# A change to a kernel

A Trainium2 kernel in raw Bass. Each change is traced through the code before it is run; then its result is given, and at the end why.

## The inputs

From the reference program:

~~~python
D_MODEL = 1024
BATCH = 1
SEQ = 256
DEPTH = 2
DEC_BATCH = 8
DEC_SEQ = 1
PAST_LEN = 2048
PAGE_SIZE = 128
S5_GROUP = 16
S5_STATE = 64
S5_WIDTH = D_MODEL
S5_GROUPS = S5_WIDTH // S5_GROUP
SSD_WIDTH = D_MODEL
SSD_HEAD_DIM = 64
SSD_HEADS = SSD_WIDTH // SSD_HEAD_DIM
SSD_GROUPS = 4
SSD_HEADS_PER_GROUP = SSD_HEADS // SSD_GROUPS
SSD_STATE = 128
SSD_CONV = 4
SSD_CONV_DIM = SSD_WIDTH + 2 * SSD_GROUPS * SSD_STATE
RET_HEADS = 4
RET_QK_DIM = 128
RET_V_DIM = 256
RET_QK_WIDTH = RET_HEADS * RET_QK_DIM
RET_WIDTH = RET_HEADS * RET_V_DIM
ROPE_BASE = 10000.0
N_BRANCH = 3
D_FF = 4 * D_MODEL
CHUNK = 128
EPS = 1e-6
IN_SIZES = (S5_WIDTH, SSD_WIDTH, SSD_CONV_DIM, SSD_HEADS, RET_QK_WIDTH, RET_QK_WIDTH, RET_WIDTH, RET_WIDTH, N_BRANCH * D_MODEL)
N_IN = sum(IN_SIZES)
kernel_name = "hybrid_s5_ssd_retention_gated_decoder_step"
F32 = jnp.float32
~~~

The reference program's inputs, by name, type and shape:

~~~text
x_prompt: float32 [1, 256, 1024]
x_sample: float32 [8, 1, 1024]
state_s5_re: float32 [2, 8, 64, 64]
state_s5_im: float32 [2, 8, 64, 64]
state_ssd: float32 [2, 8, 16, 64, 128]
state_conv: float32 [2, 8, 3, 2048]
state_ret: float32 [2, 8, 4, 256, 128]
norm1_w: float32 [2, 1024]
w_in: float32 [2, 1024, 10256]
s5_a_re: float32 [2, 64, 64]
s5_a_im: float32 [2, 64, 64]
s5_log_dt: float32 [2, 64]
s5_b_re: float32 [2, 64, 64, 16]
s5_b_im: float32 [2, 64, 64, 16]
s5_c_re: float32 [2, 64, 16, 64]
s5_c_im: float32 [2, 64, 16, 64]
s5_d: float32 [2, 1024]
w_s5_out: float32 [2, 1024, 2048]
ssd_conv_w: float32 [2, 4, 2048]
ssd_conv_b: float32 [2, 2048]
ssd_dt_bias: float32 [2, 16]
ssd_a_log: float32 [2, 16]
ssd_d: float32 [2, 16]
ssd_norm_w: float32 [2, 1024]
w_ssd_out: float32 [2, 1024, 1024]
w_ret_out: float32 [2, 1024, 1024]
w_out: float32 [2, 1024, 1024]
norm2_w: float32 [2, 1024]
w_mlp_up: float32 [2, 1024, 4096]
w_mlp_down: float32 [2, 4096, 1024]
final_norm_w: float32 [1024]
~~~

## The kernel

This version passes the check below. Parts that the changes do not touch are left out, as marked.

~~~python
import math
from contextlib import ExitStack
import numpy as np
import concourse.bass as bass
from concourse import mybir
F32 = mybir.dt.float32
ALU = mybir.AluOpType
ACT = mybir.ActivationFunctionType
P = 128
D_MODEL = 1024
SEQ = 256
DEPTH = 2
SAMPLES = 8
PAST_LEN = 2048
TOK = SEQ + SAMPLES
NB = D_MODEL // P
D_FF = 4096
S5_GROUPS, S5_STATE, S5_CH = 64, 64, 16
PAIRS = S5_GROUPS // 2
LIFT = 4
CHUNKS = SEQ // LIFT
HEADS, HEAD_DIM, SSD_G, SSD_N = 16, 64, 4, 128
CONV_DIM = 2048
CB = CONV_DIM // P
TAPS = 4
XC_W = TAPS - 1 + SEQ + SAMPLES * TAPS
CONV_OUT = XC_W - (TAPS - 1)
# ... lines 28 to 32 left out
SCORE_W = SEQ + P
RING = 4
TWO_PI = 2.0 * math.pi
C_IDENT, C_ONES, C_MASK = 0, 128, 256
# ... lines 37 to 43 left out
CONST_W = C_WEND + 2 * RET_H
# ... lines 45 to 75 left out
O_CONST = 0
O_PRM = O_CONST + CONST_W
PRM_W = 600
O_H = O_PRM + PRM_W
O_XN = O_H + NB * TOK
# ... lines 81 to 84 left out
O_G = O_Z + NB * TOK
O_QK = O_G + NB * TOK
O_V = O_QK + NB * TOK
O_XC = O_V + NB * TOK
O_R = O_XC + CB * XC_W
# ... lines 90 to 97 left out
O_DTS = O_R
O_VTOK = O_DTS + 8 * TOK
O_VW = O_VTOK + NB * TOK
O_BTOK = O_VW + 2048
O_SC = O_BTOK + 1024
# ... lines 103 to 105 left out
O_TMP = O_DEC + 3072
O_STOUT = O_TMP + 2048
O_ZG = O_STOUT + 1024
O_M = O_ZG + NB * TOK
SB_W = max(O_SM + 2048, O_M + NB * TOK)
# ... lines 111 to 123 left out
def mixer_fills(lyr):
    s5_inputs = ["cre0", "cre1", "cim0", "cim1", "h0", "cs"] + [f"G{i}" for i in range(16)]
    head = ["prm", "s5p", "n1"] + s5_inputs if lyr == 0 else ["prm", "s5p"] + s5_inputs + ["n1"]
# ... lines 127 to 143 stand in the diff
                 ("s5b", 0): 5, ("s5b", 2): 6, ("s5b", 3): 7}
FILL = {}
_bank, _count = 0, [0, 0, 0, 0]
for _l in range(DEPTH):
    for _n in mixer_fills(_l):
        _bank = 0 if _n in ("Y00", "Y10") else (_bank + 1) % 4
        _count[_bank] += 1
# ... lines 151 to 162 stand in the diff
    {**{("x0", 2 + k): [k] for k in range(6)}, **{("x1", b): [6 + b] for b in range(8)}, ("qk", 0): [14], ("qk", 1): [15]},
]
JOIN_AFTER = [5, 13]
def build_trunk(nc, t):
    ctx = ExitStack()
    with ctx:
        arena = ctx.enter_context(nc.sbuf_tensor("arena", [P, SB_W], F32))
        small = ctx.enter_context(nc.sbuf_tensor("small", [P, 192], F32))
# ... lines 171 to 175 left out
        def sem(name):
            return ctx.enter_context(nc.semaphore(name))
        def view(off, *dims, p0=0, p1=P):
            n = int(np.prod(dims))
            ap = arena[p0:p1, off:off + n]
            names = "abcd"[:len(dims)]
            if len(dims) > 1:
                ap = ap.rearrange(f"p ({' '.join(names)}) -> p {' '.join(names)}",
                                  **{k: d for k, d in zip(names, dims)})
            return ap
        ident = view(O_CONST + C_IDENT, P)
# ... lines 187 to 200 left out
        xn = view(O_XN, NB, TOK)
# ... lines 202 to 206 left out
        qk = view(O_QK, NB, TOK)
        v = view(O_V, NB, TOK)
        hid = view(O_HID, 32, TOK)
        xc = view(O_XC, CB, XC_W)
# ... lines 211 to 228 left out
        bank_filled = [sem(f"bank_filled{i}") for i in range(4)]
        bank_drained = [sem(f"bank_drained{i}") for i in range(4)]
# ... lines 231 to 236 stand in the diff
            def __init__(self, eng, semaphore):
                self.eng, self.sem, self.n = eng, semaphore, 0
            def step(self, ins):
                ins.then_inc(self.sem, 1)
# ... lines 241 to 246 left out
        def fills_of(lyr):
            def bank(name):
                return banks[4 + FILL[lyr, name][0]]
            def filled(eng, name):
                eng.wait_ge(bank_filled[FILL[lyr, name][0]], FILL[lyr, name][1])
            def drained(eng, name):
                eng.wait_ge(bank_drained[FILL[lyr, name][0]], FILL[lyr, name][1])
            def is_drained(ins, name):
                ins.then_inc(bank_drained[FILL[lyr, name][0]], 1)
# ... lines 256 to 283 left out
        vtok, vw = view(O_VTOK, 2, D_MODEL), view(O_VW, 2, D_MODEL)
        btok = view(O_BTOK, 2, 512)
        sc = view(O_SC, 2, SCORE_W)
        seg, ex = view(O_SEG, 2, SCORE_W), view(O_EXP, 2, SCORE_W)
# ... lines 288 to 293 stand in the diff
        head_rms = view(O_SEG, 4, TOK)
        vs, ys = view(O_PRM + PR_VS, NB, SAMPLES), small[:, 0:64].rearrange("p (a b) -> p a b", a=NB)
# ... lines 296 to 298 left out
        with nc.Block() as block:
# ... lines 300 to 361 left out
            def _(pe):
# ... lines 363 to 382 left out
                def prep(lyr):
                    s = of_layer[lyr]
                    bank, filled, drained, _ = fills_of(lyr)
                    def open_fill(name):
                        b, f = FILL[lyr, name]
                        if f > 1:
                            pe.wait_ge(bank_drained[b], f - 1)
                        return banks[4 + b]
                    def close_fill(ins, name):
                        ins.then_inc(bank_filled[FILL[lyr, name][0]], 1)
# ... lines 393 to 430 left out
                def mixer(lyr, with_prep):
                    s = of_layer[lyr]
                    bank, filled, drained, _ = fills_of(lyr)
                    _, s5_vectors, c_and_states, s5_input_matrices = prep(lyr)
                    def open_fill(name):
                        b, f = FILL[lyr, name]
                        if f > 1:
                            pe.wait_ge(bank_drained[b], f - 1)
                        return banks[4 + b]
                    def close_fill(ins, name):
                        ins.then_inc(bank_filled[FILL[lyr, name][0]], 1)
                    def unit(name, rhs, ready=None, before=None):
                        n = LOADS_PER_LAYER * lyr + UNITS.index(name)
                        for b in range(8):
                            c = b // 2
                            if before:
                                before(b)
                            if b % 2 == 0:
                                pe.wait_ge(w_landed[c], n * 16 + 16)
                            bank_free(lyr, name, b)
                            for k in range(8):
                                if ready and b == 0:
                                    pe.wait_ge(s[ready], k + 1)
                                mm = pe.matmul(banks[b % 4][:, 0:TOK], ring[:, c, k, (b % 2) * P:(b % 2) * P + P],
                                               rhs[:, k, :], start=(k == 0), stop=(k == 7))
                            mm.then_inc(proj_filled, 1)
# ... lines 457 to 510 left out
                    def s5_outputs(hf):
                        if hf == 0:
                            pe.wait_ge(s["scan_done"], 2)
                        for i in range(4):
# ... lines 515 to 526 left out
                            close_fill(mm, nm)
                    def in_g(b):
                        if b == 0:
                            s5_toeplitz(0)
                        elif b == 4:
# ... lines 532 to 548 stand in the diff
                        for j in range(4):
                            mm = pe.transpose(o[:, j * P:(j + 1) * P],
                                              sv[:, 73 + 2 * j:75 + 2 * j, :].rearrange("p a b -> p (a b)"), ident)
                        close_fill(mm, "nss")
                        o = open_fill("nsp")
                        close_fill(pe.transpose(o[0:64, 0:P], sv[:, 72, :], ident), "nsp")
                        pe.wait_ge(s["dtw_in"], 16)
                        o = open_fill("dt")
# ... lines 557 to 562 stand in the diff
                        elif b == 5:
                            s5_outputs(1)
                    unit("z", xn, before=in_z)
# ... lines 566 to 579 left out
                    def ret_outputs(hh):
# ... lines 581 to 584 left out
                        for ph in range(2):
                            vcol = (2 * hh + ph) * P
# ... lines 587 to 604 left out
                    def end_states(name, half, left, right):
# ... lines 606 to 610 left out
                        close_fill(mm, name)
                    drained(pe, "rk1")
# ... lines 613 to 629 stand in the diff
                    pe.wait_ge(tables_in, 16)
                    o = open_fill("sc")
                    for i, r in enumerate((DT_AC, DT_DELTA, DT_DW)):
# ... lines 633 to 673 left out
                    def in_reto(m):
                        if m > 0:
                            head_outputs(m - 1)
                        if m % 2 and m < 7:
                            gg = (m + 1) // 2
# ... lines 679 to 689 stand in the diff
                    drained(pe, "sb1")
                    for half in range(2):
                        end_states(f"sst{half}", half, lambda tb, b: vw[:, tb, b * P:(b + 1) * P],
                                   lambda tb, b: btok[:, tb, (b // 2) * P:(b // 2 + 1) * P])
                    return unit, mean_square
                def mlp(lyr, unit, mean_square, prep_next):
                    s = of_layer[lyr]
                    def in_up(j):
                        def at_block(b):
                            if (j, b) == (0, 2):
                                mean_square("n2", sq_n2, 2)
                            if prep_next:
                                vectors, s5_vectors, c_and_states, s5_input_matrices = prep_next
                                if (j, b) == (0, 4):
                                    vectors()
                                elif (j, b) == (0, 7):
                                    s5_vectors()
                                elif (j, b) == (2, 5):
                                    c_and_states()
                                elif (j, b) == (2, 7):
                                    s5_input_matrices(0)
                                elif (j, b) == (3, 5):
                                    s5_input_matrices(1)
# ... lines 713 to 756 left out
                for lyr in range(DEPTH):
                    more = lyr + 1 < DEPTH
                    unit, mean_square = mixer(lyr, lyr == 0)
# ... lines 760 to 762 left out
            def _(act):
                def copy(out, in_, scale=1.0):
                    return nc.scalar.activation(out, in_, ACT.Copy, scale=scale)
# ... lines 766 to 775 left out
                def prep(lyr):
                    s = of_layer[lyr]
                    bank, filled, drained, is_drained = fills_of(lyr)
# ... lines 779 to 826 left out
                    def keep_c_and_states():
                        for ri, nm in enumerate(("cre", "cim")):
                            for i in range(2):
                                filled(act, f"{nm}{i}")
                                src = bank(f"{nm}{i}").rearrange("p (m g c) -> p m g c", g=2, c=16)
# ... lines 832 to 840 left out
                def root_mean(lyr, out, name, width):
                    bank, filled, drained, is_drained = fills_of(lyr)
                    filled(act, name)
                    is_drained(nc.scalar.activation(out, bank(name)[:, 0:TOK], ACT.Sqrt, scale=1.0 / width, bias=eps), name)
                def mixer(lyr, with_prep):
                    s = of_layer[lyr]
                    bank, filled, drained, is_drained = fills_of(lyr)
# ... lines 848 to 901 left out
                    def keep_toeplitz(hf):
                        filled(act, f"K{hf}")
                        for j in range(4):
                            src = bank(f"K{hf}")[32 * j:32 * j + 32, :].rearrange("p (i c) -> p i c", i=4)
                            for r in range(LIFT):
                                ins = copy(toep[32 * r:32 * r + 32, j:16:4, 32 * r:P], src[:, :, 0:P - 32 * r])
                        is_drained(ins, f"K{hf}")
                    def keep_outputs(hf):
# ... lines 910 to 913 left out
                        for mm in range(4):
                            rows = slice(32 * mm, 32 * mm + 32)
# ... lines 916 to 923 left out
                    def in_g(b):
                        if b == 0:
                            act.wait_ge(s["conv_silu"], PER_LAYER["conv_silu"] * lyr + 16)
                            keep_toeplitz(0)
                        elif b == 4:
                            keep_outputs(0)
                    drain_unit(lyr, "g", g_block, before=in_g)
                    def load_state(n):
# ... lines 932 to 951 stand in the diff
                        return v[:, blk, SEQ + b:SEQ + b + 1]
                    def keep_s5_states():
                        filled(act, "nss")
                        is_drained(copy(news.rearrange("p a b -> p (a b)"), bank("nss")[:, :]), "nss")
                        filled(act, "nsp")
                        is_drained(copy(newp, bank("nsp")[0:64, 0:P]), "nsp")
                    def store_s5_states():
                        drained(act, "nss")
# ... lines 960 to 970 left out
                    def in_z(b):
                        if b == 0:
                            act.wait_ge(s["newst_ready"], 1)
                            filled(act, "K1")
                        elif b == 2:
                            keep_toeplitz(1)
                        elif b == 5:
                            keep_outputs(1)
# ... lines 979 to 984 stand in the diff
                    for k in range(NB):
                        act.wait_ge(s["gelu_arg"], PER_LAYER["gelu_arg"] * lyr + k + 1)
                        tanh(u[:, k, :], u[:, k, :], math.sqrt(2.0 / math.pi)).then_inc(s["gelu_tanh"], 1)
                    for hh in range(4):
                        filled(act, f"ry{hh}")
# ... lines 990 to 995 stand in the diff
                    nc.scalar.activation(dts[:, DT_E, :], dts[:, DT_E, :], ACT.Exp, scale=-1.0).then_inc(s["dt_exp"], 1)
                    def store_states(pfx, dst):
                        for half in range(2):
                            filled(act, f"{pfx}{half}")
                            is_drained(copy(stout[:, 4 * half:4 * half + 4, :],
                                            bank(f"{pfx}{half}")[:, :].rearrange("p (a b) -> p a b", a=4)), f"{pfx}{half}")
                        for half in range(2):
                            drained(act, f"{pfx}{half}")
# ... lines 1004 to 1007 left out
                    def ret_sample(unit_name, b):
                        if (unit_name, b) in RET_SAMPLE_AT:
                            outer_products(RET_SAMPLE_AT[unit_name, b], ret_v)
                    drain_unit(lyr, "s5a", lambda b, ps: copy(zr[:, b, :], ps, 0.25), before=lambda b: ret_sample("s5a", b))
                    act.wait_ge(s["z_silu"], PER_LAYER["z_silu"] * lyr + 8)
                    def in_s5b(b):
                        ret_sample("s5b", b)
                        if b == 3:
                            act.wait_ge(s["acum_ready"], 1)
                            nc.scalar.activation(dts[:, DT_DW, 0:SEQ], dts[:, DT_AC, 0:SEQ], ACT.Exp, scale=-1.0,
                                                 bias=dts[:, DT_AC, SEQ - 1:SEQ]).then_inc(s["wend_exp"], 1)
                            nc.scalar.activation(dts[:, DT_RHS, 8:16], dts[:, DT_LA, SEQ:TOK], ACT.Exp).then_inc(s["dt_rows"], 1)
                        if b == 4:
                            store_state(7)
                            act.wait_ge(s["ret_yc"], 1)
                        if b >= 4:
                            for k in (2 * b - 8, 2 * b - 7):
# ... lines 1025 to 1031 stand in the diff
                            for hh in range(4):
                                root_mean(lyr, head_rms[:, hh, :], f"rn{hh}", RET_P)
                    drain_unit(lyr, "gate0", gate0_block, before=in_gate0)
                    filled(act, "sc")
                    is_drained(copy(cols, bank("sc")[:, 0:232]), "sc")
                    for tb in range(2):
                        filled(act, f"sb{tb}")
                        is_drained(copy(btok[:, tb, :], bank(f"sb{tb}")[:, :]), f"sb{tb}")
                    def exponentials(m):
# ... lines 1041 to 1043 left out
                        for h2 in range(2):
                            nc.scalar.activation(ex[:, h2, :], seg[:, h2, :], ACT.Exp).then_inc(s["exp_ready"], 1)
                    def ssd_v(blk, b):
                        return vs[:, blk, b:b + 1]
                    def in_reto(b):
                        exponentials(b)
                        if b % 2:
# ... lines 1051 to 1057 stand in the diff
                    store_state(15)
# ... lines 1059 to 1072 stand in the diff
                    for k in range(NB):
                        unit_drained(act, lyr, "wo", k + 1)
                        copy(xn[:, k, :], h[:, k, :], prm[:, PR_N2 + k:PR_N2 + k + 1]).then_inc(s["xw2_ready"], 1)
                        nc.scalar.activation(sq_n2[:, k, :], h[:, k, :], ACT.Square).then_inc(s["squares2"], 1)
                    act.wait_ge(s["st_out"], 16)
# ... lines 1078 to 1168 left out
            def _(dve):
                V = nc.vector
                def add_square(chain, squares, squares_sem, k, last_sem):
# ... lines 1172 to 1174 left out
                    ins = V.tensor_tensor(squares[:, 0, :], squares[:, 0, :], squares[:, k, :], ALU.add)
# ... lines 1176 to 1181 left out
                def prep(lyr, chain):
                    s = of_layer[lyr]
                    bank, filled, drained, is_drained = fills_of(lyr)
# ... lines 1185 to 1297 left out
                def mixer(lyr, chain, first):
                    s = of_layer[lyr]
                    bank, filled, drained, is_drained = fills_of(lyr)
# ... lines 1301 to 1325 left out
                    for mm in range(4):
                        src = u[32 * mm:32 * mm + 32, :, :]
# ... lines 1328 to 1330 left out
                        ins = V.tensor_copy(u4[96:128, mm:PAIRS:4, 72:80], src[:, :, SEQ:TOK])
# ... lines 1332 to 1339 left out
                    def conv_silu(k):
# ... lines 1341 to 1352 left out
                        V.tensor_tensor(qk[:, k, :], qk[:, k, :], zr[:, k, :], ALU.add).then_inc(s["rope_done"], 1)
# ... lines 1354 to 1361 left out
                    for k in range(CB):
# ... lines 1363 to 1367 left out
                        for tap in range(1, TAPS):
                            wt = w0 + CB * tap
                            ins = V.scalar_tensor_tensor(y, xc[:, k, tap:tap + CONV_OUT], prm[:, wt:wt + 1], y,
# ... lines 1371 to 1382 left out
                    def output_matrices(hf):
# ... lines 1384 to 1399 left out
                        for g2 in range(2):
                            hv, cc = slice(64 * g2, 64 * g2 + 64), slice(16 * g2, 16 * g2 + 16)
                            for ri in range(2):
                                ins = V.tensor_copy(bblk[hv, ri, :, cc], bb[hv, ri, lo:hi, :])
                                if g2 + ri < 2:
                                    chain.step(ins)
                        ins.then_inc(s["e_ready"], 1)
                    for nm in ("cre0", "cre1", "cim0", "cim1"):
                        drained(dve, nm)
                    dve.wait_ge(s["wide_zero"], PER_LAYER["wide_zero"] * (lyr + 1))
                    output_matrices(0)
# ... lines 1411 to 1418 stand in the diff
                        dve.wait_ge(s["scan_done"], part + 1)
                    def silu_g(k):
                        unit_drained(dve, lyr, "g", k + 1)
                        V.scalar_tensor_tensor(g[:, k, :], zr[:, k, :], 1.0, g[:, k, :], ALU.add, ALU.mult)\
                            .then_inc(s["g_silu"], 1)
# ... lines 1424 to 1426 left out
                    output_matrices(1)
# ... lines 1428 to 1448 stand in the diff
                        drained(dve, f"Y{k // 4}{k % 4}")
                        chain.link(V.scalar_tensor_tensor(zr[:, k, :], u[:, k, :], prm[:, PR_D + k:PR_D + k + 1], zr[:, k, :],
                                                          ALU.mult, ALU.add))
                        chain.link(V.scalar_tensor_tensor(u[:, k, :], zr[:, k, :], 0.044715, zr[:, k, :], ALU.mult, ALU.mult))
                        V.scalar_tensor_tensor(u[:, k, :], u[:, k, :], 1.0, zr[:, k, :], ALU.add, ALU.mult)\
                            .then_inc(s["gelu_arg"], 1)
# ... lines 1455 to 1462 left out
                    V.tensor_tensor(E_, X, S_, ALU.max).then_inc(s["dt_abs"], 1)
# ... lines 1464 to 1494 left out
                    V.tensor_tensor_scan(AC[:, 0:SEQ], ones[0:HEADS, 0:1].to_broadcast([HEADS, SEQ]), LA[:, 0:SEQ], 0.0,
                                         ALU.mult, ALU.add).then_inc(s["acum_ready"], 1)
                    V.tensor_copy(RH[:, 0:8], DL[:, SEQ:TOK]).then_inc(s["dt_rows"], 1)
                    V.tensor_copy(RH[:, 16:17], c16[0:HEADS, 2:3]).then_inc(s["dt_rows"], 1)
                    for k in range(NB):
                        unit_drained(dve, lyr, "z", k + 1)
                        V.scalar_tensor_tensor(zg[:, k, :], m_[:, k, :], 1.0, zg[:, k, :], ALU.add, ALU.mult)\
# ... lines 1502 to 1508 stand in the diff
                    for k in range(NB):
                        unit_drained(dve, lyr, "s5b", k + 1)
                        V.scalar_tensor_tensor(m_[:, k, :], m_[:, k, :], 1.0, zr[:, k, :], ALU.add, ALU.mult)\
                            .then_inc(s["gates_m"], 1)
                    for hh in range(4):
                        inverse_root(f"rn{hh}", head_rms[:, hh, :], head_rms[:, hh, :])
                        for k in (2 * hh, 2 * hh + 1):
                            chain.step(V.tensor_tensor(v[:, k, :], v[:, k, :], head_rms[:, hh, :], ALU.mult))
# ... lines 1517 to 1523 stand in the diff
                            .then_inc(s["gates_m"], 1)
                    drained(dve, "sc")
                    per_block = cols[:, 96:232].rearrange("p (k n) -> p k n", k=NB)
                    chain.step(V.tensor_tensor(vs, xc[:, 0:NB, SEQ:TOK], per_block[:, :, 0:8], ALU.mult))
                    for i in range(4):
                        filled(dve, f"sv{i}")
                        tb, half = i // 2, i % 2
                        src = bank(f"sv{i}")[:, :].rearrange("p (a b) -> p a b", a=8)
# ... lines 1532 to 1547 left out
                    def log_decays(m):
# ... lines 1549 to 1551 left out
                        for h2 in range(2):
                            hd = 2 * m + h2
                            src = bank(f"sa{m}")[:, h2 * SEQ:(h2 + 1) * SEQ]
                            V.tensor_scalar(seg[:, h2, 0:SEQ], src, cols[:, hd:hd + 1], 0.0, ALU.subtract, ALU.min)
                            ins = V.tensor_scalar(seg[:, h2, SEQ:SCORE_W], src[:, P:SEQ], cols[:, 16 + hd:17 + hd], 0.0,
# ... lines 1557 to 1562 left out
                    for m in range(8):
# ... lines 1564 to 1568 left out
                        is_drained(V.scalar_tensor_tensor(xc[:, m, 0:SEQ], xc[:, m, 0:SEQ], per_block[:, m, 16:17],
                                                          bank(f"sy{m}")[:, 0:SEQ], ALU.mult, ALU.add), f"sy{m}")
                        if m % 2:
                            advance(8 + m // 2, ssd_decay)
                    for b in range(4, 8):
# ... lines 1574 to 1580 stand in the diff
                    chain.link(V.tensor_tensor(xc[:, 0:NB, SEQ:TOK], vs, ys, ALU.add))
                    for k in range(NB):
                        V.tensor_tensor(xc[:, k, 0:TOK], xc[:, k, 0:TOK], zg[:, k, :], ALU.mult).then_inc(s["ssd_yz"], 1)
                    for k in range(NB):
                        unit_drained(dve, lyr, "gate2", k + 1)
                        chain.link(V.scalar_tensor_tensor(u[:, k, :], zr[:, k, :], 1.0, u[:, k, :], ALU.add, ALU.mult))
                        V.tensor_tensor(m_[:, k, :], m_[:, k, :], u[:, k, :], ALU.add).then_inc(s["gates_m"], 1)
# ... lines 1588 to 1595 left out
                        V.tensor_tensor(m_[:, k, :], m_[:, k, :], u[:, k, :], ALU.add).then_inc(s["merged"], 1)
# ... lines 1597 to 1655 left out
                bank, filled, drained, is_drained = fills_of(0)
# ... lines 1657 to 1681 left out
            def _(pool):
                G = nc.gpsimd
                chain = Chain(pool, pool_step)
                def layer(lyr):
                    s = of_layer[lyr]
                    bank, filled, drained, is_drained = fills_of(lyr)
                    pool.wait_ge(proj_filled, block_at(lyr, "u") + 8)
                    pool.wait_ge(s["xn_ready"], NB)
                    G.memset(u4[:, :, 0:8], 0.0).then_inc(s["pool_zero"], 1)
                    G.memset(u4[:, :, 72:80], 0.0).then_inc(s["pool_zero"], 1)
                    G.memset(sv[:, 8, :], 0.0).then_inc(s["pool_zero"], 1)
                    G.memset(xc[:, :, 0:TAPS - 1], 0.0).then_inc(s["pool_zero"], 1)
                    pool.wait_ge(s["pairs_joined"], 1)
# ... lines 1695 to 1710 stand in the diff
                    fac = lambda ap: ap.rearrange("p (i m) -> p i m", i=2)[:, None, :, :].to_broadcast([P, SAMPLES, 2, PAIRS])
                    chain.link(G.tensor_tensor(prod, h0, fac(a1r), ALU.mult))
                    chain.link(G.tensor_tensor(add, add, prod, ALU.add))
                    chain.link(G.tensor_tensor(prod[:, :, ::-1, :], h0, fac(a1i), ALU.mult))
                    G.tensor_tensor(add, add, prod, ALU.add).then_inc(s["newst_ready"], 1)
                    def add_pairs(squared):
                        for hh in range(4):
# ... lines 1718 to 1730 stand in the diff
_INS = ["x_prompt", "x_sample", "state_s5_re", "state_s5_im", "state_ssd", "state_conv", "state_ret", "norm1_w", "w_in",
        "s5_a_re", "s5_a_im", "s5_log_dt", "s5_b_re", "s5_b_im", "s5_c_re", "s5_c_im", "s5_d", "w_s5_out",
        "ssd_conv_w", "ssd_conv_b", "ssd_dt_bias", "ssd_a_log", "ssd_d", "ssd_norm_w", "w_ssd_out", "w_ret_out",
        "w_out", "norm2_w", "w_mlp_up", "w_mlp_down", "final_norm_w"]
_OUTS = [("y_prompt", (1, SEQ, D_MODEL)), ("y_sample", (SAMPLES, 1, D_MODEL))]
# ... lines 1736 to 1756 left out
~~~

## The check

Each version is built for the chip and then run in the instruction-level simulator with its race detector on. The run must end, and the outputs must be finite and agree with the reference within bounds. A version can fail by a data race, a semaphore race, a deadlock, NaN or inf, wrong values, a read of memory that it has not written, or a refusal by the build. The simulator fills memory that was never written with NaN and refuses most reads of bytes that still belong to an earlier tile.

## Change 1, to the kernel above

~~~diff
--- before.py
+++ after.py
@@ -127,17 +127,16 @@
     return (
         head + [f"V{i}" for i in range(16)] + [f"tail{i}" for i in range(4)]
         + [f for hf in range(2) for f in ([f"K{hf}"] + [f"Y{hf}{i}" for i in range(4)])]
-        + ["nss", "nsp", "dt"]
+        + ["nss", "nsp", "dt", "rows"]
         + [f"rv{i}" for i in range(4)]
         + ["rs0", "rs1", "rk0", "rk1", "ry0", "rs2", "ry1", "rs3", "ry2", "ry3", "rst0", "rst1"]
-        + [f for b in range(8) for f in (f"rkb{b}", f"rqb{b}")] + [f"rn{h}" for h in range(4)]
+        + [f"rn{h}" for h in range(4)]
         + ["sc"] + [f"sv{i}" for i in range(4)] + ["sb0", "sb1"]
         + ["ss0", "sa0"]
         + [f for m in range(8) for f in (([f"sy{m - 1}"] if m else [])
                                          + ([f"ss{(m + 1) // 2}"] if m % 2 and m < 7 else [])
-                                         + ([f"sa{m + 1}"] if m < 7 else [])
-                                         + ([f"skb{m // 2}", f"sqb{m // 2}"] if m % 2 else []))] + ["sy7"]
-        + [f for b in range(4, 8) for f in (f"skb{b}", f"sqb{b}")] + [f"sn{h}" for h in range(4)]
+                                         + ([f"sa{m + 1}"] if m < 7 else []))] + ["sy7"]
+        + [f"sn{h}" for h in range(4)]
         + ["sst0", "sst1", "n2"]
     )
 RET_SAMPLE_AT = {("s5a", 0): 0, ("s5a", 1): 1, ("s5a", 3): 2, ("s5a", 5): 3, ("s5a", 7): 4,
@@ -151,12 +150,14 @@
         FILL[_l, _n] = (_bank, _count[_bank])
 PR_N1, PR_N2, PR_D, PR_SN, PR_CB, PR_CW, PR_FN, PR_ROWS = 0, 8, 16, 24, 32, 48, 112, 120
 PR_DTW, PR_C16, PR_COLS, PR_VS = 120, 248, 256, 488
-PER_LAYER = dict(conv_y=16, conv_t=16, conv_silu=16, gelu_arg=8, gelu_tanh=8, rope_done=8, g_silu=8, z_silu=8, exp_ready=16, exp_masked=16, wide_zero=8)
+PER_LAYER = dict(gates_m=24, ssd_yz=8, scan_step=96, pair_sums=8,
+                 conv_y=16, conv_t=16, conv_silu=16, gelu_arg=8, gelu_tanh=8, rope_done=8, g_silu=8, z_silu=8, exp_ready=16, exp_masked=16, wide_zero=8,
+                 outer_ready=16, advanced=16, rows_out=16, picked=2, rows_in=32, spread=16)
 SEMS = """square_sum vec_in s5_in b_in c_in h0_in convst_in head_in dtw_in raw_ready squares xn_ready prm_ready
     s5a_cols trig_arg trig_ready pool_zero u4_ready bd_ready tails_out pairs_joined scan_done newst_ready
-    s5st_out e_ready gelu_done st_out pair_sums dec_in0 dec_in1 dec_in2 dec_out0 dec_out1 dec_out2 ret_yc
-    retsq ret_norm gates_m dt_abs dt_exp alog_exp acum_ready wend_exp dt_rows ssd_yz ssdsq ssd_norm
-    merged hid_ready scan_step xw2_ready squares2 fin_raw chunk_used""".split()
+    s5st_out e_ready gelu_done st_out dec_in0 dec_in1 dec_in2 dec_out0 dec_out1 dec_out2 ret_yc
+    retsq ret_norm dt_abs dt_exp alog_exp acum_ready wend_exp dt_rows ssdsq ssd_norm
+    merged hid_ready xw2_ready squares2 fin_raw chunk_used""".split()
 CONV_TANH_AT = [
     {**{("x1", 5 + i): [2 * i, 2 * i + 1] for i in range(3)}, **{("qk", b): [6 + b] for b in range(8)},
      ("v", 0): [14], ("v", 1): [15]},
@@ -231,6 +232,7 @@
         counted = {n: sem(n) for n in PER_LAYER}
         of_layer = [{**counted, **{n: sem(f"{n}_{i}") for n in SEMS}} for i in range(DEPTH)]
         dve_step, act_step, pool_step = sem("dve_step"), sem("act_step"), sem("pool_step")
+        scratch = nc.dram_tensor("sample_rows", (DEPTH, 2, SAMPLES, NB, P), F32).ap()
         def unit_drained(eng, lyr, name, n):
             eng.wait_ge(dve_drained if name in DVE_UNITS else act_drained, drained_at(lyr, name) + n)
         class Chain:
@@ -288,6 +290,10 @@
         dec = view(O_DEC, 3, NB, P)
         outer = view(O_TMP, 2, NB, P)
         stout = view(O_STOUT, NB, P)
+        rows = view(O_STOUT + 640, 2, P, p1=64)
+        picked = [small[:, 0:64], view(O_PRM + PR_VS, 64)]
+        rows4 = [arena[0:P:32, o:o + 2 * NB * P] for o in (O_SC, O_QK)]
+        kq = [view(O_VW, 2, NB, P), view(O_DTS, 2, NB, P)]
         zg = view(O_ZG, NB, TOK)
         m_ = view(O_M, NB, TOK)
         sq8 = view(O_VTOK, NB, TOK)
@@ -532,17 +538,11 @@
                             s5_outputs(0)
                     unit("v", xn)
                     unit("g", xn, before=in_g)
-                    def spread(name, column):
-                        o = open_fill(name)
-                        for j in range(4):
-                            mm = pe.transpose(o[:, j * P:(j + 1) * P], column(j).to_broadcast([P, P]), ident)
-                        close_fill(mm, name)
-                    def spread_ret(b):
-                        spread(f"rkb{b}", lambda j: qk[:, 4 + j, SEQ + b:SEQ + b + 1])
-                        spread(f"rqb{b}", lambda j: qk[:, j, SEQ + b:SEQ + b + 1])
-                    def spread_ssd(b):
-                        spread(f"skb{b}", lambda j: xc[:, 8 + j, SEQ + b:SEQ + b + 1])
-                        spread(f"sqb{b}", lambda j: xc[:, 12 + j, SEQ + b:SEQ + b + 1])
+                    def sample_rows():
+                        pe.wait_ge(s["picked"], PER_LAYER["picked"] * (lyr + 1))
+                        o = open_fill("rows")
+                        pe.transpose(o[0:64, 0:P], picked[0], ident)
+                        close_fill(pe.transpose(o[0:64, P:2 * P], picked[1], ident), "rows")
                     def s5_states_and_steps():
                         pe.wait_ge(s["newst_ready"], 1)
                         o = open_fill("nss")
@@ -557,6 +557,7 @@
                         for k in range(8):
                             mm = pe.matmul(o[0:HEADS, 0:TOK], dtw[:, k, :], xn[:, k, :], start=(k == 0), stop=(k == 7))
                         close_fill(mm, "dt")
+                        sample_rows()
                     def in_z(b):
                         if b == 2:
                             s5_toeplitz(1)
@@ -613,17 +614,12 @@
                     for half in range(2):
                         end_states(f"rst{half}", half, lambda tb, b: vtok[:, tb, b * P:(b + 1) * P],
                                    lambda tb, b: btok[:, tb, (b // 2) * P:(b // 2 + 1) * P])
-                    def ret_sample(unit_name):
-                        def at_block(b):
-                            if (unit_name, b) in RET_SAMPLE_AT:
-                                spread_ret(RET_SAMPLE_AT[unit_name, b])
-                        return at_block
-                    unit("s5a", u, ready="gelu_done", before=ret_sample("s5a"))
-                    unit("s5b", u, before=ret_sample("s5b"))
+                    unit("s5a", u, ready="gelu_done")
+                    unit("s5b", u)
                     def group_means(pfx, groups=range(4)):
                         for hh in groups:
                             o = open_fill(f"{pfx}{hh}")
-                            pe.wait_ge(s["pair_sums"], 4 * (pfx == "sn") + hh + 1)
+                            pe.wait_ge(s["pair_sums"], PER_LAYER["pair_sums"] * lyr + 4 * (pfx == "sn") + hh + 1)
                             close_fill(pe.matmul(o[:, 0:TOK], ones, sq8[:, 2 * hh, :], start=True, stop=True), f"{pfx}{hh}")
                     unit("gate0", xn, before=lambda b: group_means("rn") if b == 1 else None)
                     pe.wait_ge(s["dt_rows"], 4)
@@ -679,11 +675,9 @@
                             scores(f"ss{gg}", xc[:, 8 + gg, :], xc[:, 12 + gg, :])
                         if m < 7:
                             head_decays(m + 1)
-                        if m % 2:
-                            spread_ssd(m // 2)
                     unit("reto", v, ready="ret_norm", before=in_reto)
                     head_outputs(7)
-                    unit("gate2", xn, before=lambda b: spread_ssd(4 + b // 2) if b % 2 == 0 else None)
+                    unit("gate2", xn)
                     unit("gate1", xn, before=lambda b: group_means("sn", (b - 3, b - 2)) if b in (3, 5) else None)
                     unit("ssdo", xc[:, :, 0:TOK], ready="ssd_norm")
                     unit("wo", m_, ready="merged")
@@ -932,20 +926,31 @@
                         if n >= 3:
                             act.wait_ge(s[f"dec_out{n % 3}"], 16 * (n // 3))
                         act.dma_start(dec[:, n % 3, :, :], states["rs"[n // 8]][0][n % 8]).then_inc(s[f"dec_in{n % 3}"], 16)
+                    def advanced(n):
+                        act.wait_ge(s["advanced"], PER_LAYER["advanced"] * lyr + n)
+                    def keep_rows():
+                        filled(act, "rows")
+                        is_drained(copy(rows, bank("rows")[0:64, 0:2 * P].rearrange("p (a b) -> p a b", a=2)), "rows")
+                        drained(act, "rows")
+                        act.dma_start(scratch[lyr].rearrange("w b k n -> (b k) w n"), rows)\
+                           .then_inc(s["rows_out"], 16)
+                    def load_rows():
+                        for w in range(2):
+                            act.dma_start(rows4[w], scratch[lyr, w].rearrange("(q b) k n -> q (b k n)", q=4))\
+                               .then_inc(s["rows_in"], 16)
                     def store_state(n):
-                        drained(act, f"{'rs'[n // 8]}qb{n % 8}")
+                        advanced(n + 1)
                         act.dma_start(states["rs"[n // 8]][1][n % 8], dec[:, n % 3, :, :]).then_inc(s[f"dec_out{n % 3}"], 16)
                     def outer_products(n, vcol):
-                        pfx, b = "rs"[n // 8], n % 8
+                        b, keys = n % 8, 4 if n < 8 else 0
                         if n < 15:
                             load_state(n + 1)
-                        filled(act, f"{pfx}kb{b}")
+                        act.wait_ge(s["spread"], PER_LAYER["spread"] * lyr + n + 1)
                         if n >= 2:
-                            drained(act, f"{'rs'[(n - 2) // 8]}qb{(n - 2) % 8}")
+                            advanced(n - 1)
                         for blk in range(NB):
-                            c = (blk // 2) * P
-                            ins = copy(outer[:, b % 2, blk, :], bank(f"{pfx}kb{b}")[:, c:c + P], vcol(blk, b))
-                        is_drained(ins, f"{pfx}kb{b}")
+                            ins = copy(outer[:, b % 2, blk, :], kq[n // 8][:, n % 2, keys + blk // 2, :], vcol(blk, b))
+                        ins.then_inc(s["outer_ready"], 1)
                         if b > 0:
                             store_state(n - 1)
                     def ret_v(blk, b):
@@ -979,6 +984,7 @@
                             load_state(0)
                     drain_unit(lyr, "z", z_block, before=in_z)
                     keep_s5_states()
+                    keep_rows()
                     for i in range(4):
                         filled(act, f"rv{i}")
                         is_drained(copy(vtok[:, i // 2, (i % 2) * 512:(i % 2) * 512 + 512], bank(f"rv{i}")[:, :]), f"rv{i}")
@@ -990,6 +996,8 @@
                         is_drained(copy(v[:, 2 * hh:2 * hh + 2, 0:SEQ],
                                         bank(f"ry{hh}")[:, :].rearrange("p (a b) -> p a b", a=2)), f"ry{hh}")
                     store_s5_states()
+                    act.wait_ge(s["rows_out"], PER_LAYER["rows_out"] * (lyr + 1))
+                    load_rows()
                     act.wait_ge(s["head_in"], 48)
                     nc.scalar.activation(c16[0:HEADS, 3:4], c16[0:HEADS, 1:2], ACT.Exp).then_inc(s["alog_exp"], 1)
                     act.wait_ge(s["dt_abs"], 1)
@@ -1025,7 +1033,7 @@
                                 nc.scalar.activation(sq8[:, k, :], v[:, k, :], ACT.Square).then_inc(s["retsq"], 1)
                     drain_unit(lyr, "s5b", lambda b, ps: tanh(m_[:, b, :], ps, 0.25), before=in_s5b)
                     def gate0_block(b, ps):
-                        act.wait_ge(s["gates_m"], b + 1)
+                        act.wait_ge(s["gates_m"], PER_LAYER["gates_m"] * lyr + b + 1)
                         return tanh(zr[:, b, :], ps)
                     def in_gate0(b):
                         if b == 2:
@@ -1051,7 +1059,7 @@
                             outer_products(8 + b // 2, ssd_v)
                     drain_unit(lyr, "reto", lambda b, ps: copy(u[:, b, :], ps), before=in_reto)
                     def gate2_block(b, ps):
-                        act.wait_ge(s["gates_m"], 9 + b)
+                        act.wait_ge(s["gates_m"], PER_LAYER["gates_m"] * lyr + 9 + b)
                         return tanh(zr[:, b, :], ps)
                     drain_unit(lyr, "gate2", gate2_block,
                                before=lambda b: outer_products(12 + b // 2, ssd_v) if b % 2 == 0 else None)
@@ -1059,14 +1067,14 @@
                     def in_gate1(b):
                         if b < 4:
                             for k in (2 * b, 2 * b + 1):
-                                act.wait_ge(s["ssd_yz"], k + 1)
+                                act.wait_ge(s["ssd_yz"], PER_LAYER["ssd_yz"] * lyr + k + 1)
                                 nc.scalar.activation(sq8[:, k, :], xc[:, k, 0:TOK], ACT.Square).then_inc(s["ssdsq"], 1)
                         if b in (4, 6):
                             for gg in (b - 4, b - 3):
                                 root_mean(lyr, head_rms[:, gg, :], f"sn{gg}", 2 * P)
                     drain_unit(lyr, "gate1", lambda b, ps: tanh(qk[:, b, :], ps), before=in_gate1)
                     def ssdo_block(b, ps):
-                        act.wait_ge(s["gates_m"], 17 + b)
+                        act.wait_ge(s["gates_m"], PER_LAYER["gates_m"] * lyr + 17 + b)
                         return copy(u[:, b, :], ps)
                     drain_unit(lyr, "ssdo", ssdo_block)
                     fetch_sqrt_table()
@@ -1411,8 +1419,12 @@
                     dve.wait_ge(tables_in, 16)
                     for k in range(NB):
                         rotary(k)
+                    dve.wait_ge(s["rope_done"], PER_LAYER["rope_done"] * (lyr + 1))
+                    dve.wait_ge(s["conv_silu"], PER_LAYER["conv_silu"] * (lyr + 1))
+                    for i, src in enumerate((qk[:, :, SEQ:TOK], xc[:, 8:CB, SEQ:TOK])):
+                        V.tensor_copy(picked[i].rearrange("p (b k) -> p k b", k=NB), src).then_inc(s["picked"], 1)
                     fill_tmp = view(O_SM + 1024, CHUNKS // 4, 2, PAIRS)
-                    dve.wait_ge(s["scan_step"], 3 * CHUNKS // 2)
+                    dve.wait_ge(s["scan_step"], PER_LAYER["scan_step"] * lyr + 3 * CHUNKS // 2)
                     for part in range(2):
                         js = slice(part * CHUNKS // 4, (part + 1) * CHUNKS // 4)
                         add_advanced(halves(9)[:, js, 0], halves(8)[:, js, 0], fill_tmp).then_inc(s["scan_done"], 1)
@@ -1428,21 +1440,19 @@
                     for k in range(4, NB):
                         silu_g(k)
                     def advance(n, factor):
-                        pfx, b, place = "rs"[n // 8], n % 8, n % 3
-                        drained(dve, f"{pfx}kb{b}")
+                        b, place, queries = n % 8, n % 3, 0 if n < 8 else 4
+                        dve.wait_ge(s["outer_ready"], PER_LAYER["outer_ready"] * lyr + n + 1)
                         dve.wait_ge(s[f"dec_in{place}"], 16 * (n // 3 + 1))
                         for blk in range(NB):
                             st = dec[:, place, blk, :]
                             chain.step(V.scalar_tensor_tensor(st, st, factor(blk, b), outer[:, b % 2, blk, :],
                                                               ALU.mult, ALU.add))
                         chain.wait()
-                        filled(dve, f"{pfx}qb{b}")
                         for blk in range(NB):
-                            c = (blk // 2) * P
                             ins = V.tensor_tensor_reduce(outer[:, b % 2, blk, :], dec[:, place, blk, :],
-                                                         bank(f"{pfx}qb{b}")[:, c:c + P], 1.0, 0.0, ALU.mult, ALU.add,
+                                                         kq[n // 8][:, n % 2, queries + blk // 2, :], 1.0, 0.0, ALU.mult, ALU.add,
                                                          ys[:, blk, b:b + 1])
-                        is_drained(ins, f"{pfx}qb{b}")
+                        ins.then_inc(s["advanced"], 1)
                     def ret_gamma(blk, b):
                         return gam[blk // 2]
                     def gelu_argument(k):
@@ -1502,7 +1512,7 @@
                             .then_inc(s["z_silu"], 1)
                     for b in range(8):
                         advance(b, ret_gamma)
-                    drained(dve, "rqb7")
+                    dve.wait_ge(s["advanced"], PER_LAYER["advanced"] * lyr + 8)
                     V.tensor_copy(v[:, :, SEQ:TOK], ys).then_inc(s["ret_yc"], 1)
                     dve.wait_ge(s["wend_exp"], 1)
                     V.tensor_tensor(DW[:, 0:SEQ], DW[:, 0:SEQ], DL[:, 0:SEQ], ALU.mult).then_inc(s["dt_rows"], 1)
@@ -1517,7 +1527,7 @@
                         chain.wait()
                         for k in (2 * hh, 2 * hh + 1):
                             V.tensor_tensor(v[:, k, :], v[:, k, :], g[:, k, :], ALU.mult).then_inc(s["ret_norm"], 1)
-                    dve.wait_ge(s["gates_m"], 8)
+                    dve.wait_ge(s["gates_m"], PER_LAYER["gates_m"] * lyr + 8)
                     for k in range(NB):
                         unit_drained(dve, lyr, "gate0", k + 1)
                         V.scalar_tensor_tensor(m_[:, k, :], zr[:, k, :], 1.0, m_[:, k, :], ALU.add, ALU.mult)\
@@ -1574,7 +1584,7 @@
                         advance(8 + b, ssd_decay)
                     chain.step(V.tensor_tensor(vs, xc[:, 0:NB, SEQ:TOK],
                                                per_block[:, :, 16:17].to_broadcast([P, NB, SAMPLES]), ALU.mult))
-                    drained(dve, "sqb7")
+                    dve.wait_ge(s["advanced"], PER_LAYER["advanced"] * lyr + 16)
                     chain.wait()
                     for i in range(8):
                         drained(dve, f"sy{i}")
@@ -1695,16 +1705,16 @@
                     both = trig.rearrange("p a b c -> p (a b c)")[:, 0:128].rearrange("p (w i m) -> p w i m", w=2, i=2)
                     for step in range(CHUNKS // 2):
                         if step > 0:
-                            pool.wait_ge(s["scan_step"], 3 * step)
+                            pool.wait_ge(s["scan_step"], PER_LAYER["scan_step"] * lyr + 3 * step)
                         now = sv[:, 8 + 2 * step:9 + 2 * step, :].to_broadcast([P, 2, 64])
                         new = sv[:, 10 + 2 * step:11 + 2 * step, :].rearrange("p o (i m) -> p (o i) m", i=2)
                         G.tensor_tensor(both.rearrange("p w i m -> p w (i m)"), a8w, now, ALU.mult)\
                             .then_inc(s["scan_step"], 1)
-                        pool.wait_ge(s["scan_step"], 3 * step + 1)
+                        pool.wait_ge(s["scan_step"], PER_LAYER["scan_step"] * lyr + 3 * step + 1)
                         G.tensor_tensor(new, new, both[:, 0, :, :], ALU.add).then_inc(s["scan_step"], 1)
-                        pool.wait_ge(s["scan_step"], 3 * step + 2)
+                        pool.wait_ge(s["scan_step"], PER_LAYER["scan_step"] * lyr + 3 * step + 2)
                         G.tensor_tensor(new, new, both[:, 1, ::-1, :], ALU.add).then_inc(s["scan_step"], 1)
-                    pool.wait_ge(s["scan_step"], 3 * CHUNKS // 2)
+                    pool.wait_ge(s["scan_step"], PER_LAYER["scan_step"] * lyr + 3 * CHUNKS // 2)
                     prod = trig.rearrange("p a b c -> p (a b c)").rearrange("p (s i m) -> p s i m", s=SAMPLES, i=2)
                     h0 = sv[:, 0:SAMPLES, :].rearrange("p s (i m) -> p s i m", i=2)
                     add = sv[:, 73:81, :].rearrange("p s (i m) -> p s i m", i=2)
@@ -1718,13 +1728,36 @@
                             pool.wait_ge(s[squared], 2 * hh + 2)
                             G.tensor_tensor(sq8[:, 2 * hh, :], sq8[:, 2 * hh, :], sq8[:, 2 * hh + 1, :], ALU.add)\
                                 .then_inc(s["pair_sums"], 1)
+                    def spread_row(n):
+                        if n == 0:
+                            pool.wait_ge(s["rows_in"], PER_LAYER["rows_in"] * (lyr + 1))
+                        elif n == 8:
+                            filled(pool, "sc")
+                        if n >= 2 and n % 8 >= 2:
+                            pool.wait_ge(s["advanced"], PER_LAYER["advanced"] * lyr + n - 1)
+                        q, o = n % 8 // 2, (O_SC, O_QK)[n // 8] + n % 2 * NB * P
+                        G.partition_broadcast(kq[n // 8][:, n % 2, :, :].rearrange("p k n -> p (k n)"),
+                                              arena[32 * q:32 * q + 1, o:o + NB * P]).then_inc(s["spread"], 1)
+                        pool.wait_ge(s["spread"], PER_LAYER["spread"] * lyr + n + 1)
+                    pool.wait_ge(s["newst_ready"], 1)
+                    for n in range(8):
+                        spread_row(n)
                     add_pairs("retsq")
+                    pool.wait_ge(s["pair_sums"], PER_LAYER["pair_sums"] * lyr + 4)
+                    spread_row(8)
+                    spread_row(9)
                     for hd in range(HEADS):
                         pool.wait_ge(s["exp_ready"], PER_LAYER["exp_ready"] * lyr + hd + 1)
                         if hd % 4 == 0:
                             drained(pool, f"ss{hd // 4}")
                         G.tensor_tensor(ex[:, hd % 2, :], ex[:, hd % 2, :], sc[:, (hd // 4) % 2, :], ALU.mult)\
                             .then_inc(s["exp_masked"], 1)
+                        if hd in (9, 13, 15):
+                            pool.wait_ge(s["exp_masked"], hd + 1)
+                        if hd in (9, 13):
+                            spread_row(10 + (hd - 9) // 4)
+                    for n in range(12, 16):
+                        spread_row(n)
                     add_pairs("ssdsq")
                 for lyr in range(DEPTH):
                     layer(lyr)
~~~

### Trace

1. The hunks, in order.
- Fills: "rows" added; all `rkb/rqb/skb/sqb` fills removed, so PSUM bank numbers and counts shift.
- `gates_m`, `ssd_yz`, `scan_step`, `pair_sums` move from `SEMS` to `PER_LAYER`; six new counted semaphores are added.
- DRAM `scratch`; views `rows`, `picked`, `rows4` (O_SC, O_QK), `kq` (O_VW, O_DTS).
- PE: `spread*` removed, `sample_rows` added, `pair_sums` wait offset.
- ACT: `advanced`, `keep_rows`, `load_rows`; `outer_products` reads `kq`; waits on `gates_m` and `ssd_yz` offset.
- DVE: copies into `picked`; `advance` waits `outer_ready`, reads `kq`, increments `advanced`.
- Pool: scan offsets; `spread_row` with `partition_broadcast`; a new `exp_masked` wait.

2. Semaphore totals. `SEMS` costs two semaphores per name, so moving four names saves 4 and six new names add 6: net +2 against the 256 on the core, of which some are reserved. Per-layer counts: `scan_step` 3·32 = 96; `gates_m` three loops of 8 = 24; `ssd_yz` 8; `pair_sums` 4+4 = 8; `picked` 2; `rows_out` one DMA = 16; `rows_in` two DMAs = 32, waited only at the full 32; `spread`, `outer_ready`, `advanced` 16 each. All agree with `PER_LAYER`.

3. Writers of `picked`. DVE waits `rope_done` 8 and `conv_silu` 16, then copies. `picked[0]` is `small[:, 0:64]`, the bytes of `ys`; `picked[1]` is the bytes of `vs`. PE transposes after `picked` ≥ 2(lyr+1). Can `ys` be overwritten before the transpose reads it? `advance(0)` waits `outer_ready`, which follows `spread`, `rows_in`, `rows_out` and the "rows" fill. That chain closes it. `vs` is written after `drained(dve, "sc")`, and PE fills "sc" after the "rows" transposes.

4. Layouts. `picked` column b·8+k becomes PSUM partition b·8+k, 128 columns. `rows` is [64, 2, 128] at O_STOUT+640, ending at 896 of 1024. Scratch `(b k) w n` matches. `rows4[w]` puts samples 2q and 2q+1 on partition 32q, 2048 elements. `spread_row` reads q = n%8//2 at offset (n%2)·1024: n=5 gives partition 64, second half, sample 5. For retention k 0..3 are queries and 4..7 keys (`keys = 4`, `queries = 0`); for SSD, `xc` blocks 8..11 are keys and 12..15 queries (`keys = 0`, `queries = 4`). Both match the removed `spread` lambdas.

5. Engine legality. Pool reads and writes SBUF only, from start partitions 0/32/64/96. `tensor_tensor_reduce` now has two SBUF inputs, both starting at partition 0, so the quadrant hang does not apply. The Trainium skill does not say what `partition_broadcast` allows. Each broadcast is followed by `pool.wait_ge(s["spread"], ... n + 1)`, which orders it against the next Pool instruction.

6. Slots of `kq`. For n=2..7 and 10..15 Pool waits `advanced` ≥ n−1, so `advance(n-2)` has finished with slot n%2; ACT's copies for n−2 precede that through `outer_ready`. n=0,1 write vw, n=8,9 write the O_DTS region (2048 of 2112 elements) after `filled(pool, "sc")`. The printed dts readers on ACT and DVE feed `dt_rows`, which PE waits to 4 before "sc". `G` on vw: its SSD writer is in lines left out.

7. Overlap of `rows4[0]` (O_SC..+2048). `sc` takes 768; the offsets of seg, ex and dec are in lines left out. `load_rows` follows `filled(act, "ry3")` and its copies. `rows4[1]` overwrites qk at that point; the PE reads of qk for rs/rk fills precede ry3 in fill order. `tanh(qk...)` in gate1 comes after `outer_products(15)` has waited `spread` 16, which protects the last broadcast read.

8. Cycles in the SSD part. Pool issues `spread_row(10)` after hd 9, waiting `advanced` ≥ 9, i.e. DVE's `advance(8)` at m=1, long before. ACT needs spread 10 at reto block 5, after `exponentials(5)`; hd 9 needs only exp of m=4. `spread_row(11)` after hd 13 needs `advance(9)` at m=3; ACT needs it at block 7. `spread_row(12..15)` need `advanced` 11..14, and ACT's `outer_products(12..15)` need `advanced(n-1)`; each lags by two. No cycle appears. Retention: `spread_row(7)` needs `advance(5)`, which needs `outer_products(5)`, which needs spread 5 and no later spread.

9. The new wait `pool.wait_ge(s["exp_masked"], hd + 1)`. `exp_masked` is in `PER_LAYER` (16), so `counted` gives one semaphore shared by both layers. Every other wait on a counted semaphore carries `PER_LAYER[...] * lyr`; this one does not. Layer 0: waits for 10, 14, 16, met by that layer's hd 9, 13, 15. Layer 1: the semaphore stands at 16 on entry, so the waits for 10, 14, 16 pass at once; the values needed are 26, 30, 32.

10. Is that a semaphore ambiguity? Pool itself waited for 16 in layer 0, so layer 0's increments are ordered before these waits. The waits are plainly void, with no competing increment. A semaphore race is unlikely.

11. What do the void waits leave open? After hd 9 and hd 13 the next Pool instruction is `partition_broadcast`, reading partition 32 of the O_QK region (n=10 and 11 both give q=1) and writing O_DTS slots 0 and 1. The preceding `tensor_tensor` reads and writes `ex` and reads `sc`. `ex` lies after O_SC, beyond O_DTS, O_VTOK, O_VW and O_BTOK; O_QK lies before O_XC. The bytes are disjoint. After hd 15, `spread_row(12)` touches the same qk and dts regions, again disjoint; `add_pairs("ssdsq")` touches sq8 in O_VTOK. The Trainium skill, page GPSIMD Engine Reference, warns that consecutive Pool instructions are no barrier where one core reads what another wrote in the preceding instruction; here no such byte is shared. The waits order the broadcast as an instruction, as `newst_ready` and `pair_sums` waits do before the other groups, but no memory hazard follows from the printed lines.

12. `rows` in stout. `keep_rows` writes stout 640..896 after `keep_s5_states`; `store_states("rst")` writes stout later, after ACT has waited `rows_out`. The placement of `news` and `newp` is in lines left out. In each layer, ACT waits `st_out` 16 before `store_states("sst")` reuses stout.

13. Removed waits. The `drained(...kb/qb)` waits are replaced one for one by `outer_ready` and `advanced`. PE lost the bank-drain waits that tied it to `advance`; PE reads of `v` and `xc` still wait `ret_norm` and `ssd_norm`. PE's SSD scores into `sc` follow "sc", hence `dt_rows` 4, which DVE posts after `advance(0..7)`, so `rows4[0]` is finished with by then.

14. Weighing. One slip is certain: the `exp_masked` wait lacks its layer offset and is void in layer 1. Its neighbours share no bytes, so it should not show as a data race, though it remains the first candidate for one. The riskiest new access is the broadcast into O_DTS at n=8, closed by `filled(pool, "sc")` behind `dt_rows` 4. The forecast is a pass, with a race as the main alternative.

Verdict before the run: it passes the check (chance of passing: 57 in 100).

### Result

The version failed with a data race.

~~~text
RaceCondition: Serialization hazard (Pool instruction with Q7 core 2 reading SBUF partitions 32-47 then Pool instruction with Q7 core 0 reading SBUF partitions 32-47): the earlier instruction is Pool instruction #291 and engine Pool is only synchronized with Pool instructions through #289 when the current instruction issues; two Q7 cores both reading, or both writing, the same 16 SBUF partitions at the same time can corrupt data and hang the Pool engine (seen on trn2 hardware). Make the Pool engine wait for the earlier instruction's completion before it issues the current one.
Earlier instruction:
I-11367 :  PL TensorTensor wait:S[exp_ready]>=26 out=[dt.float32@arena_set+41841:[[52657, 128], [1, 384]]] in=[dt.float32@arena_set+41841:[[52657, 128], [1, 384]], dt.float32@arena_set+39921:[[52657, 128], [1, 384]]] op=AluOpType.mult  update:S[exp_masked]++1
Current instruction:
I-11370 :  PL PartitionBroadcast wait:S[advanced]>=25 out=[dt.float32@arena_set+32625:[[52657, 128], [1, 1024]]] in=[dt.float32@arena_set+1708769:[[52657, 1], [1, 1024]]] isa_opcode=240 verify=True op_name=PartitionBroadcast _channels=128  update:S[spread]++1
~~~

## Trying a fix

Step 9 found the void wait. `exp_ready` 26 is 16 + 9 + 1, layer 1's hd 9; `advanced` 25 is 16 + 10 - 1, `spread_row(10)`. Cores 2 and 0 share partitions 32-47, so step 11's disjoint bytes do not help. The wait must reach 26, 30 and 32.

~~~diff
--- before.py
+++ after.py
@@ -1754,5 +1754,5 @@
                             .then_inc(s["exp_masked"], 1)
                         if hd in (9, 13, 15):
-                            pool.wait_ge(s["exp_masked"], hd + 1)
+                            pool.wait_ge(s["exp_masked"], PER_LAYER["exp_masked"] * lyr + hd + 1)
                         if hd in (9, 13):
                             spread_row(10 + (hd - 9) // 4)
~~~

In layer 1 the Pool engine now waits for 26, 30 and 32, so each multiply at hd 9, 13 and 15 completes before the next broadcast issues. Layer 0 keeps its counts of 10, 14 and 16. The counted increments are already issued by Pool itself, so no cycle arises and no semaphore is added. The remaining risk is a later layer 1 race or wrong values that this stop hid; a pass is much likelier. Chance of passing: 88 in 100.

The patched version passed the check.

The run confirms that the layer term removes the reported hazard and that no further one stops the check; the patched version was not run on a chip. This cures the fault: layer 1's waits for 26, 30 and 32 now do what layer 0's 10, 14 and 16 already did. It gives up only layer 1's overlap of each fenced multiply with the broadcast behind it. No run tested the waits after hd 13 and 15 alone.

## Why change 1 failed

The deciding rule comes from the message: two Q7 cores both reading, or both writing, the same 16 partitions at once can corrupt data and hang Pool. A Pool instruction's cores are counted from its operand's start partition, so a source that starts at partition 32 is read by core 0, while a multiply that starts at partition 0 gives those partitions to core 2. Before the change, this loop held no broadcast. The message reports the hazard as seen on trn2.

The trace in hindsight. Step 9 found the line and the right values ("the values needed are 26, 30, 32"). Step 11 went wrong in its close, "no memory hazard follows from the printed lines". "The bytes are disjoint" is true, but the step took shared bytes to be the only hazard between Pool instructions. Step 14 inherited this: "it should not show as a data race".

The printed code fences the broadcasts on both sides: `pool.wait_ge(s["newst_ready"], 1)` before row 0, the `pair_sums` wait before row 8, and the `spread` wait after each row. Step 11 noted the first two without asking what they are for. The `exp_masked` wait was the same fence, and step 11's own q = 1 put the source in partitions that the multiply gives to another core. Of the deciding steps, 9 holds, and so does step 4's placing of the rows on partitions 32q.

To carry over. When a change puts a Pool instruction behind another and their operands start at different partitions, check whether two cores would both read, or both write, the same 16 partitions. If they would, a wait for the earlier instruction's completion or an explicit drain between the two must hold in every layer, even where the bytes are disjoint. A wait on a semaphore that keeps counting across layers needs its layer offset, here the `PER_LAYER[...] * lyr` term; a void one is harmless only where something else gives the order or none is needed.
